# A change to a kernel

A Trainium2 kernel in Tile. Each change is traced through the code before it is run; then its result is given, and at the end why.

## The inputs

From the reference program:

~~~python
D_MODEL = 1024
BATCH = 1
SEQ = 512
DEPTH = 2
CTX_LEN = 256
GRID_W = 64
EPS = 1e-6
N_MOD = 9
D_FF = 2816
FNET_GROUPS = 4
FNET_GROUP_DIM = 128
FNET_DIM = FNET_GROUPS * FNET_GROUP_DIM
NA_HEADS = 8
NA_HEAD_DIM = 64
NA_DIM = NA_HEADS * NA_HEAD_DIM
NA_KH = 8
NA_KW = 16
AB_IN_DIM = FNET_DIM + 3 * NA_DIM
AB_OUT_DIM = FNET_DIM + NA_DIM
MLA_HEADS = 8
MLA_NOPE = 128
MLA_ROPE = 64
MLA_V = 128
MLA_Q_RANK = 384
MLA_KV_RANK = 128
MLA_IN_DIM = MLA_Q_RANK + MLA_KV_RANK + MLA_ROPE
ROPE_BASE = 10000.0
Q_BLOCK = 128
N_EVEN = (DEPTH + 1) // 2
N_ODD = DEPTH // 2
kernel_name = "hybrid_fnet_natten_mla_macaron_dit"
_drawn_inputs = setup_inputs
def setup_inputs(seed: int = 0) -> dict:
    key = jax.random.key(seed)
    ks = jax.random.split(key, 24)
    f32 = jnp.float32
    def nrm(k, shape, std):
        return jax.random.normal(k, shape, f32) * std
    return {
        "x": nrm(ks[0], (BATCH, SEQ, D_MODEL), 1.0),
        "c": nrm(ks[1], (BATCH, D_MODEL), 1.0),
        "ctx": nrm(ks[2], (BATCH, CTX_LEN, D_MODEL), 1.0),
        "c_ctx": nrm(ks[3], (D_MODEL,), 1.0),
        "ada_w": nrm(ks[4], (DEPTH, D_MODEL, N_MOD * D_MODEL), 0.5 * D_MODEL ** -0.5),
        "ada_b": nrm(ks[5], (DEPTH, N_MOD * D_MODEL), 0.02),
        "norm_g": 1.0 + nrm(ks[6], (DEPTH, 3, D_MODEL), 0.02),
        "ffn_w_gate": nrm(ks[7], (DEPTH, 2, D_MODEL, D_FF), D_MODEL ** -0.5),
        "ffn_w_up": nrm(ks[8], (DEPTH, 2, D_MODEL, D_FF), D_MODEL ** -0.5),
        "ffn_w_down": nrm(ks[9], (DEPTH, 2, D_FF, D_MODEL), D_FF ** -0.5),
        "ab_w_in": nrm(ks[10], (N_EVEN, D_MODEL, AB_IN_DIM), D_MODEL ** -0.5),
        "ab_rpb": nrm(ks[11], (N_EVEN, NA_HEADS, 2 * NA_KH - 1, 2 * NA_KW - 1), 0.1),
        "ab_w_out": nrm(ks[12], (N_EVEN, AB_OUT_DIM, D_MODEL), AB_OUT_DIM ** -0.5),
        "mla_w_in": nrm(ks[13], (N_ODD, D_MODEL, MLA_IN_DIM), D_MODEL ** -0.5),
        "mla_g_q": 1.0 + nrm(ks[14], (N_ODD, MLA_Q_RANK), 0.02),
        "mla_g_kv": 1.0 + nrm(ks[15], (N_ODD, MLA_KV_RANK), 0.02),
        "mla_w_uq": nrm(ks[16], (N_ODD, MLA_Q_RANK, MLA_HEADS * (MLA_NOPE + MLA_ROPE)), MLA_Q_RANK ** -0.5),
        "mla_w_uk": nrm(ks[17], (N_ODD, MLA_KV_RANK, MLA_HEADS * MLA_NOPE), MLA_KV_RANK ** -0.5),
        "mla_w_uv": nrm(ks[18], (N_ODD, MLA_KV_RANK, MLA_HEADS * MLA_V), MLA_KV_RANK ** -0.5),
        "mla_w_o": nrm(ks[19], (N_ODD, MLA_HEADS * MLA_V, D_MODEL), (MLA_HEADS * MLA_V) ** -0.5),
        "final_g": 1.0 + nrm(ks[20], (D_MODEL,), 0.02),
    }
def setup_inputs(seed=0):
    import zlib
    import numpy as np
    out = dict(_drawn_inputs(seed))
    spreads = {}
    factors = {'ctx': 2.76,
     'norm_g': 8.0,
     'ab_rpb': 8.0,
     'mla_g_q': 8.0,
     'mla_g_kv': 8.0,
     'final_g': 2.956}
    for name, (base, spread) in spreads.items():
        noise = np.random.default_rng([zlib.crc32(name.encode()), seed]).standard_normal(out[name].shape)
        drawn = base * np.exp(spread * noise) if base else spread * noise
        out[name] = __import__('jax').numpy.asarray(drawn.astype(out[name].dtype))
    for name, factor in factors.items():
        out[name] = (out[name] * factor).astype(out[name].dtype)
    return out
~~~

## The kernel

This version passes the check below. Parts that the changes do not touch are left out, as marked.

~~~python
from contextlib import ExitStack
import numpy as np
import concourse.bass as bass
import concourse.tile as tile
from concourse import mybir
from concourse.masks import make_identity
F32 = mybir.dt.float32
F32R = mybir.dt.float32r
AF = mybir.ActivationFunctionType
ALU = mybir.AluOpType
AX = mybir.AxisListType
P = 128
D = 1024
KD = D // P
SEQ = 512
CTX = 256
T = SEQ + CTX
FF = 2816
NF = FF // P
EPS = 1e-6
NEG = -1e30
LAT = (0, SEQ, 0)
CTXG = (SEQ, CTX, 1)
BOTH = (LAT, CTXG)
HALVES = ((0, 256, 0), (256, 256, 0))
NH = 260
NC = 130
def _program(tc, A, stages=None):
    nc = tc.nc
    es = ExitStack()
    PS = bass.MemoryType.PSUM
    def pool(name, bufs, stack=es, **kw):
        return stack.enter_context(tc.tile_pool(name=name, bufs=bufs, **kw))
# ... lines 34 to 38 left out
    ident = const.tile([P, P], F32, name="ident")
    make_identity(nc, ident)
    ones = const.tile([P, P], F32, name="ones")
    nc.vector.memset(ones, 1.0)
    eps = const.tile([P, 1], F32, name="eps")
    nc.vector.memset(eps, EPS)
    def cload(name, shape):
        t = const.tile(shape, F32, name="c_" + name)
        nc.scalar.dma_start(t, A[name])
        return t
    cond = cload("cond", [P, KD, 2])
    adab = cload("ada_b", [P, 2, 9 * KD, 2])
# ... lines 51 to 54 left out
    sc = const.tile([P, KD, 2], F32, name="sc")
    nc.scalar.activation(sc, cond, AF.Silu)
    sel = const.tile([P, KD, 4, 32], F32R, name="sel")
    nc.vector.memset(sel.bitcast(F32), 0.0)
    for q in range(4):
        nc.scalar.copy(sel[:, :, q, 0:2], sc)
        nc.vector.tensor_tensor(sel[:, :, q, 2:4], sc, sel[:, :, q, 0:2].bitcast(F32), op=ALU.subtract)
    onesel = const.tile([P, 2, 4, 32], F32R, name="onesel")
    nc.vector.memset(onesel.bitcast(F32), 0.0)
    for v in range(2):
        nc.scalar.copy(onesel[:, v, :, v:v + 1], ones[:, 0:4].rearrange("p (a b) -> p a b", b=1))
    xk = []
    for k in range(KD):
        xk.append(const.tile([P, T], F32, name=f"x{k}"))
        nc.scalar.dma_start(xk[k][:, 0:SEQ], A["xT"][k][:, 0:SEQ])
    for k in range(KD):
        nc.scalar.dma_start(xk[k][:, SEQ:T], A["xT"][k][:, SEQ:T])
    mod = [[const.tile([P, KD, 2], F32, name=f"mod{l}_{m}") for m in range(9)] for l in range(2)]
    amul = [[const.tile([P, KD, 2], F32, name=f"am{l}_{j}") for j in range(3)] for l in range(2)]
    def split(hi, lo, src):
        nc.scalar.copy(hi, src)
        nc.vector.tensor_tensor(lo, src, hi.bitcast(F32), op=ALU.subtract)
    def wload(src, cols=1024, pool=None):
        pool = pool or wp
        w = w32p.tile([P, 1024], F32, name="w32")
        nc.sync.dma_start(w[:, :cols], src)
        hi = pool.tile([P, 1024], F32R, name="whi", bufs=None if pool is wp else 2)
        lo = pool.tile([P, 1024], F32R, name="wlo", bufs=None if pool is wp else 2)
        split(hi[:, :cols], lo[:, :cols], w[:, :cols])
        return hi, lo
    def mod_done(l, m):
        j, kind = divmod(m, 3)
        if kind == 1:
            nc.vector.scalar_tensor_tensor(amul[l][j], mod[l][m], 1.0, ng[:, 3 * l + j],
                                           op0=ALU.add, op1=ALU.mult)
        if kind == 2 and j != 1:
            nc.vector.tensor_scalar(mod[l][m], mod[l][m], 0.5, None, op0=ALU.mult)
    def mod_spread(l, m, ps, ncol, tpool):
        t = tpool.tile([P, 1024], F32, name="gt")
        nc.vector.transpose(t, ps)
        tv = t.rearrange("p (n q j) -> p n q j", q=4, j=32)
        for q in range(4):
            r = slice(32 * q, 32 * q + 32)
            o = mod[l][m][r]
            nc.vector.tensor_tensor(o, tv[r, :, q, 0:2], adab[r, l, m * KD:(m + 1) * KD, :], op=ALU.add)
            if ncol == 4:
                nc.vector.tensor_tensor(o, o, tv[r, :, q, 2:4], op=ALU.add)
        mod_done(l, m)
    def gemv_first(ps_pool, tpool):
        for m in (1, 0):
            ps = ps_pool.tile([P, 1024], F32, name="bg")
            for k in range(KD):
                wh, wl = wload(A["ada_w"][0, k * P:(k + 1) * P, m * D:(m + 1) * D])
                st_ = sel[:, k].rearrange("p a b -> p (a b)")
                for half in range(2):
                    c = slice(half * 512, (half + 1) * 512)
                    nc.tensor.matmul(ps[:, c], st_, wh[:, c], start=(k == 0), stop=False)
                    nc.tensor.matmul(ps[:, c], st_, wl[:, c], start=False, stop=(k == KD - 1))
            mod_spread(0, m, ps, 4, tpool)
    def after(inst, dep):
        tc.add_manual_dep(inst.ins, dep.ins.name,
                          mybir.DependencyInfo(mybir.DependencyClass.NoSync, mybir.DependencyReason.DATA),
                          reason="order")
    def gemv(l, m, acc_pool, ps_pool, dep=None):
        acc = [acc_pool.tile([P, 1024], F32, name=f"gacc{v}") for v in range(2)]
        for k in range(KD):
            w = w32p.tile([P, 1024], F32, name="w32")
            nc.sync.dma_start(w, A["ada_w"][l, k * P:(k + 1) * P, m * D:(m + 1) * D])
            for v in range(2):
                if k == 0:
                    i = nc.vector.tensor_scalar(acc[v], w, sc[:, k, v:v + 1], None, op0=ALU.mult)
                    if dep is not None:
                        after(i, dep)
                else:
                    nc.vector.scalar_tensor_tensor(acc[v], w, sc[:, k, v:v + 1], acc[v],
                                                   op0=ALU.mult, op1=ALU.add)
        ps = ps_pool.tile([P, 1024], F32, name="bg")
        for v in range(2):
            hi = wp.tile([P, 1024], F32R, name="whi")
            lo = wp.tile([P, 1024], F32R, name="wlo")
            split(hi, lo, acc[v])
            st_ = onesel[:, v].rearrange("p a b -> p (a b)")
            for half in range(2):
                c = slice(half * 512, (half + 1) * 512)
                nc.tensor.matmul(ps[:, c], st_, hi[:, c], start=(v == 0), stop=False)
                nc.tensor.matmul(ps[:, c], st_, lo[:, c], start=False, stop=(v == 1))
        mod_spread(l, m, ps, 2, acc_pool)
    def rms_rows(srcs, n, dim, np_, sm, adder=None):
        adder = adder or nc.vector
        acc = np_.tile([P, 512], F32, name="acc")
        for i, s in enumerate(srcs):
            if i == 0:
                nc.scalar.activation(acc[:, :n], s, AF.Square)
            else:
                sq = np_.tile([P, 512], F32, name="sq")
                nc.scalar.activation(sq[:, :n], s, AF.Square)
                adder.tensor_tensor(acc[:, :n], acc[:, :n], sq[:, :n], op=ALU.add)
        nt = n // P
        pst = sm.tile([P, 512], F32, name="sm")
        for i in range(nt):
            nc.tensor.matmul(pst[:, i:i + 1], acc[:, i * P:(i + 1) * P], ones[:, 0:1], start=True, stop=True)
        st = tiny.tile([P, 12], F32, name="st")
        v, r, y = st[:, 0:nt], st[:, 4:4 + nt], st[:, 8:8 + nt]
        nc.vector.tensor_scalar(v, pst[:, 0:nt], 1.0 / dim, EPS, op0=ALU.mult, op1=ALU.add)
        nc.scalar.activation(r, pst[:, 0:nt], AF.Sqrt, scale=1.0 / dim, bias=eps)
        nc.vector.reciprocal(r, r)
        nc.vector.tensor_tensor(y, r, r, op=ALU.mult)
        nc.vector.tensor_tensor(y, y, v, op=ALU.mult)
        nc.vector.tensor_scalar(y, y, -0.5, 1.5, op0=ALU.mult, op1=ALU.add)
        nc.vector.tensor_tensor(r, r, y, op=ALU.mult)
        dg = np_.tile([P, 512], F32, name="dg", bufs=1)
        for i in range(nt):
            nc.vector.tensor_scalar(dg[:, i * P:(i + 1) * P], ident, st[:, 4 + i:5 + i], None, op0=ALU.mult)
        pb = sm.tile([P, 512], F32, name="sm")
        nc.tensor.matmul(pb[:, :n], ones, dg[:, :n], start=True, stop=True)
        return pb
    def norm(l, j, groups, hh, hl, np_, sm, adder=None):
        a = amul[l][j]
        sh = mod[l][3 * j]
        for (t0, n, v) in groups:
            pb = rms_rows([xk[k][:, t0:t0 + n] for k in range(KD)], n, D, np_, sm, adder)
            for k in range(KD):
                s = slice(t0, t0 + n)
                tmp = np_.tile([P, 512], F32, name="tmp")
                nc.vector.scalar_tensor_tensor(tmp[:, :n], xk[k][:, s], a[:, k, v:v + 1], pb[:, :n],
                                               op0=ALU.mult, op1=ALU.mult)
                nc.scalar.activation(hh[k][:, s], tmp[:, :n], AF.Identity, bias=sh[:, k, v:v + 1])
                last = nc.vector.scalar_tensor_tensor(hl[k][:, s], tmp[:, :n], sh[:, k, v:v + 1],
                                                      hh[k][:, s].bitcast(F32), op0=ALU.add, op1=ALU.subtract)
        return last
    def mm3(out, whi, wlo, xhi, xlo, first=True, last=True):
        nc.tensor.matmul(out, whi, xhi, start=first, stop=False)
        nc.tensor.matmul(out, whi, xlo, start=False, stop=False)
        nc.tensor.matmul(out, wlo, xhi, start=False, stop=last)
    def proj(ps, whi, wlo, hh, hl, groups, group_major=False):
        if group_major:
            order = [(k, g) for g in groups for k in range(KD)]
        else:
            order = [(k, g) for k in range(KD) for g in groups]
        for k, (t0, n, v) in order:
            c = slice(k * P, (k + 1) * P)
            s = slice(t0, t0 + n)
            mm3(ps[:, s], whi[:, c], wlo[:, c], hh[k][:, s], hl[k][:, s], k == 0, k == KD - 1)
    def down(acts, wts, gate, groups, sm):
        na = len(acts)
        for d in range(KD):
            c = slice(d * P, (d + 1) * P)
            pd = [sm.tile([P, 512], F32, name="sm") for _ in groups]
            for p, (t0, n, v) in zip(pd, groups):
                s = slice(t0, t0 + n)
                for i in range(na):
                    mm3(p[:, :n], wts[i][0][:, c], wts[i][1][:, c], acts[i][0][:, s], acts[i][1][:, s],
                        i == 0, i == na - 1)
                nc.vector.scalar_tensor_tensor(xk[d][:, s], p[:, :n], gate[:, d, v:v + 1], xk[d][:, s],
                                               op0=ALU.mult, op1=ALU.add)
    def hpool(stack):
        hp = pool("hp", 1, stack)
        hh = [hp.tile([P, T], F32R, name=f"hh{k}") for k in range(KD)]
        hl = [hp.tile([P, T], F32R, name=f"hl{k}") for k in range(KD)]
        return hh, hl
    def ffn(l, s, groups, parts, hooks=(), first=False):
        with ExitStack() as st:
            big = pool("big", 2, st, space=PS)
            sm = pool("sm", 4, st, space=PS)
            wx = pool("wx", 1, st)
            tp = pool("tp", 2, st)
            ap = pool("ap", 4, st)
            gp = pool("gp", 1, st)
            np_ = pool("np", 2, st)
            hh, hl = hpool(st)
            if first:
                gemv_first(big, gp)
            dep = norm(l, 2 * s, parts, hh, hl, np_, sm, nc.gpsimd)
            wi = 2 * l + s
            gate = mod[l][6 * s + 2]
            acts = {}
            hooks = dict(hooks)
            def act(i, pg, pu, grps):
                if i not in acts:
                    acts[i] = (ap.tile([P, T], F32R, name="ah"), ap.tile([P, T], F32R, name="al"))
                ah, al = acts[i]
                t0 = grps[0][0]
                n = sum(g[1] for g in grps)
                sl = slice(t0, t0 + n)
                sg = tp.tile([P, T], F32, name="sg")
                nc.scalar.activation(sg[:, :n], pg[:, sl], AF.Silu)
                a32 = tp.tile([P, T], F32, name="a32", bufs=1)
                nc.vector.tensor_tensor(a32[:, :n], sg[:, :n], pu[:, sl], op=ALU.mult)
                split(ah[:, sl], al[:, sl], a32[:, :n])
            def gu(i, g, u, grps):
                pg = big.tile([P, 1024], F32, name="bg")
                pu = big.tile([P, 1024], F32, name="bg")
                if i == 0:
                    for (t0, n, v) in parts:
                        for k in range(KD):
                            c = slice(k * P, (k + 1) * P)
                            sl = slice(t0, t0 + n)
                            for ps, w in ((pg, g), (pu, u)):
                                mm3(ps[:, sl], w[0][:, c], w[1][:, c], hh[k][:, sl], hl[k][:, sl],
                                    k == 0, k == KD - 1)
                else:
                    proj(pg, g[0], g[1], hh, hl, grps)
                    proj(pu, u[0], u[1], hh, hl, grps)
                act(i, pg, pu, grps)
            def dw(i):
                return wload(A["ffn_d"][wi, i])
            e1, e2 = NF - 2, NF - 1
            for i in range(NF - 1):
                for (l_, m_) in hooks.get(i, ()):
                    gemv(l_, m_, gp, big, dep)
                g = wload(A["ffn_gu"][wi, 0, i])
                u = wload(A["ffn_gu"][wi, 1, i])
                gu(i, g, u, groups if i < e1 else parts[:1])
                if i % 2 == 0 and i >= 2:
                    pr = (i - 2, i - 1)
                    down([acts.pop(f) for f in pr], [dw(f) for f in pr], gate, groups, sm)
            w1 = (g, u)
            w2 = (wload(A["ffn_gu"][wi, 0, e2], pool=wx), wload(A["ffn_gu"][wi, 1, e2], pool=wx))
            gu(e2, *w2, parts[:1])
            dws = [dw(e1), dw(e2)]
            down([acts[e1], acts[e2]], dws, gate, parts[:1], sm)
            gu(e1, *w1, parts[1:])
            gu(e2, *w2, parts[1:])
            down([acts[e1], acts[e2]], dws, gate, parts[1:], sm)
    def fnet_na():
        gate = mod[0][5]
        dq = [[dram.tile([P, T], F32, name=f"dq{c}_{i}") for i in range(2)] for c in range(4)]
        dk = [[dram.tile([P, T], F32, name=f"dk{c}_{i}") for i in range(2)] for c in range(4)]
# ... lines 283 to 286 left out
        with ExitStack() as s1:
            big = pool("big", 2, s1, space=PS)
            sm = pool("sm", 4, s1, space=PS)
            hh, hl = hpool(s1)
            with ExitStack() as s2:
                np_ = pool("np", 2, s2)
                norm(0, 1, BOTH, hh, hl, np_, sm, nc.gpsimd)
            with ExitStack() as s2:
                tb = pool("tb", 1, s2)
                ft = pool("ft", 1, s2)
                qp = pool("qp", 2, s2)
                cdh = tb.tile([P, 256], F32R, name="cdh")
                cdl = tb.tile([P, 256], F32R, name="cdl")
                cnh = tb.tile([P, 4, 2, NH], F32R, name="cnh")
                cnl = tb.tile([P, 4, 2, NH], F32R, name="cnl")
                cch = tb.tile([P, 2, 2, NC], F32R, name="cch")
                ccl = tb.tile([P, 2, 2, NC], F32R, name="ccl")
                def tload(hi, lo, src, cols):
                    w = w32p.tile([P, 1024], F32, name="w32")
                    nc.sync.dma_start(w[:, :cols], src)
                    split(hi, lo, w[:, :cols])
                def tables():
                    tload(cdh, cdl, A["t_cd"], 256)
                    for tt in range(4):
                        tload(cnh[:, tt].rearrange("p a b -> p (a b)"),
                              cnl[:, tt].rearrange("p a b -> p (a b)"), A["t_cn"][tt], 2 * NH)
                    tload(cch.rearrange("p t a b -> p (t a b)"), ccl.rearrange("p t a b -> p (t a b)"),
                          A["t_cc"], 4 * NC)
                def project(c, group_major=False):
                    w = wload(A["ab_in"][c])
                    p = big.tile([P, 1024], F32, name="bg")
                    proj(p, w[0], w[1], hh, hl, BOTH, group_major)
                    return p
                def qk(c, which):
                    pq = project(4 + 4 * which + c)
                    qh = qp.tile([P, T], F32R, name="qh")
                    ql = qp.tile([P, T], F32R, name="ql")
                    if which == 0:
                        nc.scalar.activation(qh, pq[:, :T], AF.Copy, scale=0.125)
                        nc.vector.scalar_tensor_tensor(ql, pq[:, :T], 0.125, qh.bitcast(F32),
                                                       op0=ALU.mult, op1=ALU.subtract)
                        for i, t in enumerate((qh, ql)):
                            tb_ = t.bitcast(F32)
                            nc.gpsimd.dma_start(dq[c][i][:, 0:384], tb_[:, 64:448])
                            nc.gpsimd.dma_start(dq[c][i][:, 384:448], tb_[:, 0:64])
                            nc.gpsimd.dma_start(dq[c][i][:, 448:768], tb_[:, 448:768])
                    else:
                        split(qh, ql, pq[:, :T])
                        for i, t in enumerate((qh, ql)):
                            nc.gpsimd.dma_start(dk[c][i], t.bitcast(F32))
                def fnet(pu):
                    uh = ft.tile([P, T], F32R, name="uh")
                    ul = ft.tile([P, T], F32R, name="ul")
                    split(uh, ul, pu[:, :T])
                    a32 = ft.tile([P, T], F32, name="a32")
                    for (base, nt, ch, cl, m, half) in ((0, 4, cnh, cnl, NH, 260), (SEQ, 2, cch, ccl, NC, 129)):
                        abh = ft.tile([P, 1024], F32R, name="abh")
                        abl = ft.tile([P, 1024], F32R, name="abl")
                        for t2 in range(nt // 2):
                            pab = sm.tile([P, 512], F32, name="sm")
# ... lines 347 to 352 left out
                        pq = [sm.tile([P, 512], F32, name="sm") for _ in range(2)]
# ... lines 354 to 358 left out
                        qs = ft.tile([P, NH], F32, name="qs")
                        nc.scalar.copy(qs[:, :m], pq[1][:, 0:m])
                        n = nt * P
                        nc.vector.tensor_tensor(a32[:, base:base + half], pq[0][:, 0:half], qs[:, 0:half],
                                                op=ALU.subtract)
                        rv = slice(259, 7, -1) if base == 0 else slice(127, 0, -1)
                        nc.vector.tensor_tensor(a32[:, base + half:base + n], pq[0][:, rv], qs[:, rv], op=ALU.add)
                    ah = ap.tile([P, T], F32R, name="ah")
                    al = ap.tile([P, T], F32R, name="al")
# ... lines 368 to 377 left out
            V = vp.tile([P, 6, 8, P], F32R, name="V")
            for half in range(2):
                wv = [wload(A["ab_v"][half, kk]) for kk in range(2)]
                for tp2 in range(3):
                    pv = sm.tile([P, 512], F32, name="sm")
                    for e in range(2):
                        tt = 2 * tp2 + e
                        ts_ = slice(tt * P, (tt + 1) * P)
                        for k in range(KD):
                            wh, wl = wv[k // 4]
                            cs = slice((k % 4) * 256, (k % 4 + 1) * 256)
                            mm3(pv[:, e * 256:(e + 1) * 256], hh[k][:, ts_], hl[k][:, ts_],
                                wh[:, cs], wl[:, cs], k == 0, k == KD - 1)
                    for e in range(2):
# ... lines 392 to 395 left out
        with ExitStack() as s3:
# ... lines 397 to 405 left out
            def stacks(c, e):
                hs = slice(64 * e, 64 * e + 64)
                q = kp.tile([P, T], F32R, name="qs")
                qb = q.bitcast(F32)
                nc.sync.dma_start(qb[hs], dq[c][0][hs])
                nc.sync.dma_start(qb[hi_h if e == 0 else lo_h], dq[c][1][hs])
                kt = kp.tile([P, T], F32R, name="kd")
                kb = kt.bitcast(F32)
                nc.sync.dma_start(kb[lo_h], dk[c][0][hs])
                nc.sync.dma_start(kb[hi_h], dk[c][0][hs])
                return q, kt
            def head(h, qs, qr, kd, kl, dst, o32):
                bt = np2.tile([P, 2, 256], F32, name="bt", bufs=2)
                nc.sync.dma_start(bt, A["na_bias"][h])
                pTh = pp.tile([P, 4, 512], F32R, name="pTh")
                pTl = pp.tile([P, 4, 512], F32R, name="pTl")
                kdc = kd[:, 0:SEQ].rearrange("p (c b) -> p c b", b=P)
                klc = kl[:, 0:SEQ].rearrange("p (c b) -> p c b", b=P)
                for b in range(4):
                    cs = slice(b, b + 2) if b < 3 else slice(0, 4, 3)
                    bs = slice(b * P, (b + 1) * P)
                    ps = ss.tile([P, 512], F32, name="ss")
# ... lines 428 to 431 left out
                    s = np2.tile([P, 256], F32, name="s")
# ... lines 433 to 439 left out
                    t = tiny.tile([P, 8], F32, name="t8")
# ... lines 441 to 443 left out
                    p = np2.tile([P, 512], F32, name="p")
# ... lines 445 to 449 left out
                    dg = np2.tile([P, P], F32, name="dg")
                    nc.vector.tensor_scalar(dg, ident, t[:, 6:7], None, op0=ALU.mult)
                    pt = tps.tile([P, 512], F32, name="tps")
# ... lines 453 to 456 left out
                ps = ss.tile([P, 512], F32, name="ss")
# ... lines 458 to 462 left out
                t = tiny.tile([P, 8], F32, name="t8")
                nc.vector.tensor_reduce(t[:, 0:2], ps.rearrange("p (b k) -> p b k", b=2), op=ALU.max, axis=AX.X,
                                        negate=True)
                p = np2.tile([P, 512], F32, name="p")
# ... lines 467 to 471 left out
                pt = tps.tile([P, 512], F32, name="tps")
                for b in range(2):
                    dg = np2.tile([P, P], F32, name="dg")
# ... lines 475 to 478 left out
                ch = pp.tile([P, 512], F32R, name="ch", bufs=1)
                cl = pp.tile([P, 512], F32R, name="cl", bufs=1)
                split(ch, cl, pt)
                po = pos.tile([P, 512], F32, name="po")
# ... lines 483 to 492 left out
                ot = op.tile([P, 512], F32, name="ot")
# ... lines 494 to 496 left out
                po = pos.tile([P, 512], F32, name="po")
# ... lines 498 to 501 left out
                ot = op.tile([P, 512], F32, name="ot")
                nc.scalar.copy(ot[dst, 0:256], po[64:128, 0:256])
                nc.vector.tensor_tensor(o32[dst, SEQ:T], po[0:64, 0:256], ot[dst, 0:256], op=ALU.add)
            def na_pair(c):
                kl = kp.tile([P, T], F32R, name="kl", bufs=2)
                o32 = op.tile([P, T], F32, name="o32")
                for e in range(2):
                    q, kt = stacks(c, e)
                    if e == 0:
                        nc.sync.dma_start(kl.bitcast(F32), dk[c][1])
                    hs = slice(64 * e, 64 * e + 64)
                    head(2 * c + e, q, hs, kt, kl, hs, o32)
                return o32
            def oact(o32):
                ah = ap.tile([P, T], F32R, name="ah")
                al = ap.tile([P, T], F32R, name="al")
                split(ah, al, o32)
                return ah, al
            def dwt(f0):
                return [wload(A["ab_out"][f0 + i]) for i in range(2)]
# ... lines 522 to 536 left out
    def mla():
# ... lines 538 to 540 left out
        with ExitStack() as st:
            cp = pool("cp", 1, st)
            kvh = cp.tile([P, T], F32R, name="kvh")
            kvl = cp.tile([P, T], F32R, name="kvl")
            krh = cp.tile([P, T], F32R, name="krh")
            krl = cp.tile([P, T], F32R, name="krl")
            cth = cp.tile([P, 6, P], F32R, name="cth")
            ctl = cp.tile([P, 6, P], F32R, name="ctl")
            sq_ = ExitStack()
            rp_ = pool("rcp", 1, sq_, side="right")
            cqh = [rp_.tile([P, SEQ], F32R, name=f"cqh{i}") for i in range(3)]
            cql = [rp_.tile([P, SEQ], F32R, name=f"cql{i}") for i in range(3)]
            cos = rp_.tile([P, SEQ], F32, name="cos")
            sin = rp_.tile([P, SEQ], F32, name="sin")
            nc.scalar.dma_start(cos, A["t_cos"])
            nc.scalar.dma_start(sin, A["t_sin"])
            def rope(dst, src, tp):
                shf = tp.tile([P, SEQ], F32, name="shf", bufs=1)
                nc.vector.stream_shuffle(shf, src, [*range(16, 32), *range(16)])
                nc.vector.tensor_tensor(shf, shf, sin, op=ALU.mult)
                nc.vector.tensor_tensor(dst, src, cos, op=ALU.mult)
                nc.vector.tensor_tensor(dst, dst, shf, op=ALU.add)
# ... lines 563 to 565 left out
            with ExitStack() as s1:
# ... lines 567 to 570 left out
                def zproj(c, grps, **kw):
                    w = wload(A["mla_in"][c])
                    p = big.tile([P, 1024], F32, name="bg")
                    proj(p, w[0], w[1], hh, hl, grps, **kw)
                    return p
                p = [zproj(i, (LAT,)) for i in range(2)]
                zq = [zp.tile([P, SEQ], F32, name=f"zq{i}") for i in range(3)]
# ... lines 578 to 581 left out
                kv32 = zp.tile([P, T], F32, name="kv32")
                nc.scalar.copy(kv32, pkv[:, :T])
                pr = zproj(4, BOTH)
                zr = zp.tile([P, T], F32, name="zr")
                nc.scalar.copy(zr, pr[:, :T])
                pb = rms_rows(zq, SEQ, 384, np_, sm, nc.gpsimd)
                for i in range(3):
                    tmp = np_.tile([P, 512], F32, name="tmp")
                    nc.vector.scalar_tensor_tensor(tmp, zq[i], gq[:, i:i + 1], pb, op0=ALU.mult, op1=ALU.mult)
                    split(cqh[i], cql[i], tmp)
                for (t0, n, v) in BOTH:
                    s = slice(t0, t0 + n)
                    pb = rms_rows([kv32[:, s]], n, 128, np_, sm)
                    nc.vector.scalar_tensor_tensor(kv32[:, s], kv32[:, s], gkv[:, 0:1], pb[:, :n],
                                                   op0=ALU.mult, op1=ALU.mult)
                split(kvh, kvl, kv32)
                kr32 = zp.tile([P, SEQ], F32, name="kr32")
# ... lines 599 to 601 left out
                ptk = big.tile([P, 1024], F32, name="bg")
# ... lines 603 to 610 left out
            with ExitStack() as s2:
                qp = pool("qp", 1, s2)
                def queries(c):
# ... lines 614 to 616 left out
                    pq = big.tile([P, 1024], F32, name="bg")
# ... lines 618 to 622 left out
                    qnh = qp.tile([P, 1024], F32R, name="qnh")
                    qnl = qp.tile([P, 1024], F32R, name="qnl")
# ... lines 625 to 627 left out
                    pr_ = sm.tile([P, 512], F32, name="sm")
# ... lines 629 to 631 left out
                    zr_ = qp.tile([P, SEQ], F32, name="zr_")
                    nc.scalar.copy(zr_, pr_)
                    r32 = qp.tile([P, SEQ], F32, name="r32")
                    rope(r32, zr_, qp)
                    qre = qa.tile([P, SEQ], F32R, name=f"qre{c}")
                    qro = qa.tile([P, SEQ], F32R, name=f"qro{c}")
                    nc.scalar.copy(qre[lo_h], r32[lo_h])
                    nc.scalar.copy(qro[hi_h], r32[hi_h])
                    nc.vector.tensor_tensor(qre[hi_h], r32[lo_h], qre[lo_h].bitcast(F32), op=ALU.subtract)
                    nc.vector.tensor_tensor(qro[lo_h], r32[hi_h], qro[hi_h].bitcast(F32), op=ALU.subtract)
                    qph = qa.tile([P, 1024], F32R, name=f"qph{c}")
                    qpl = qa.tile([P, 1024], F32R, name=f"qpl{c}")
                    for e in range(2):
                        cs = slice(e * P, (e + 1) * P)
                        es_ = slice(e * 512, (e + 1) * 512)
                        pqp = sm.tile([P, 512], F32, name="sm")
# ... lines 648 to 658 left out
            def attend(c):
                w = w32p.tile([P, 1024], F32, name="w32")
                nc.sync.dma_start(w[:, :256], A["mla_ukv"][c][:, 256:512])
                uvh = up.tile([P, 256], F32R, name="uvh")
                uvl = up.tile([P, 256], F32R, name="uvl")
# ... lines 664 to 666 left out
                for e in range(2):
                    qr = hi_h if e else lo_h
                    qs = qro if e else qre
                    ah = ap.tile([P, SEQ], F32R, name="ah")
                    al = ap.tile([P, SEQ], F32R, name="al")
                    for hb in range(2):
                        pTh = pp.tile([P, 6, 256], F32R, name="pTh")
                        pTl = pp.tile([P, 6, 256], F32R, name="pTl")
                        for b2 in range(2):
# ... lines 676 to 679 left out
                            ps = ss.tile([P, 1024], F32, name="ss")
                            for (t0, n, v) in BOTH:
                                s = slice(t0, t0 + n)
                                o = ps[:, s]
                                nc.tensor.matmul(o, qph[:, qc], kvh[:, s], start=True, stop=False)
                                nc.tensor.matmul(o, qph[:, qc], kvl[:, s], start=False, stop=False)
                                nc.tensor.matmul(o, qpl[:, qc], kvh[:, s], start=False, stop=False)
                                nc.tensor.matmul(o, qs[:, bs], krh[:, s], start=False, stop=False)
                                nc.tensor.matmul(o, qs[qr, bs], krl[qr, s], start=False, stop=True)
                            t = tiny.tile([P, 8], F32, name="t8")
                            nc.vector.tensor_reduce(t[:, 0:1], ps[:, :T], op=ALU.max, axis=AX.X)
                            nc.vector.tensor_scalar(t[:, 1:2], t[:, 0:1], -scale, None, op0=ALU.mult)
                            p = bp.tile([P, T], F32, name="p")
                            nc.scalar.activation(p, ps[:, :T], AF.Exp, bias=t[:, 1:2], scale=scale,
                                                 accum_out=t[:, 2:3])
                            nc.vector.reciprocal(t[:, 3:4], t[:, 2:3])
                            dg = bp.tile([P, P], F32, name="dg")
                            nc.vector.tensor_scalar(dg, ident, t[:, 3:4], None, op0=ALU.mult)
                            pt = tps.tile([P, 1024], F32, name="tps")
                            for i in range(6):
                                nc.tensor.matmul(pt[:, i * P:(i + 1) * P], p[:, i * P:(i + 1) * P], dg,
                                                 start=True, stop=True)
                            split(pTh[:, :, b2s], pTl[:, :, b2s], pt[:, :T].rearrange("p (a b) -> p a b", b=P))
                        po = sm.tile([P, 512], F32, name="sm")
                        for i in range(6):
                            mm3(po[:, 0:256], cth[:, i, :], ctl[:, i, :], pTh[:, i, :], pTl[:, i, :], i == 0, i == 5)
                        oh = bp.tile([P, 256], F32R, name="oh")
                        ol = bp.tile([P, 256], F32R, name="ol")
                        split(oh, ol, po[:, 0:256])
                        pv = sm.tile([P, 512], F32, name="sm")
# ... lines 710 to 713 left out
                    out.append((ah, al))
                return out
            for c in range(4):
                acts = attend(c)
                wts = [wload(A["mla_o"][2 * c + i]) for i in range(2)]
                if c < 3:
                    down(acts, wts, gate, (LAT,), sm)
                else:
                    for hv in HALVES:
                        down(acts, wts, gate, (hv,), sm)
    def final():
        with ExitStack() as st:
            sm = pool("sm", 4, st, space=PS)
            np_ = pool("np", 2, st)
            fp = pool("fp", 4, st)
            for (t0, n, v) in HALVES:
                sl = slice(t0, t0 + n)
                pb = rms_rows([xk[k][:, sl] for k in range(KD)], n, D, np_, sm, nc.gpsimd)
                for k in range(KD):
                    o = fp.tile([P, 512], F32, name="o")
                    nc.vector.scalar_tensor_tensor(o[:, :n], xk[k][:, sl], fg[:, k:k + 1], pb[:, :n],
                                                   op0=ALU.mult, op1=ALU.mult)
                    nc.sync.dma_start(A["out"][k][:, sl], o[:, :n])
    if stages and stages[0] != "f0":
        with ExitStack() as st:
            big = pool("big", 2, st, space=PS)
            gp = pool("gp", 1, st)
            for l in range(2):
                if any(x in stages for x in (("m0", "f1"), ("f2", "m1", "f3"))[l]):
                    for m in range(9):
                        gemv(l, m, gp, big)
    todo = stages or ("f0", "m0", "f1", "f2", "m1", "f3")
    if "f0" in todo:
        ffn(0, 0, BOTH, BOTH, {0: [(0, 2)], **{2 * i + 1: [(0, 2 + i)] for i in range(1, 7)}}, first=True)
    if "m0" in todo:
        fnet_na()
    if "f1" in todo:
        ffn(0, 1, BOTH, BOTH, {2 * i + 1: [(1, i)] for i in range(9)})
    if "f2" in todo:
        ffn(1, 0, BOTH, BOTH)
    if "m1" in todo:
        mla()
    if "f3" in todo:
        ffn(1, 1, (LAT,), HALVES)
    final()
    es.close()
def _perm(a):
    return a.reshape(8, 64, -1).transpose(1, 0, 2).reshape(512, -1)
def _tables():
    t = {}
    d = np.arange(128, dtype=np.float64)
    ang = 2 * np.pi * ((d[:, None] * d[None]) % 128) / 128
    t["t_cd"] = np.concatenate([np.cos(ang), np.sin(ang)], 1).astype(np.float32)
    tp = np.arange(512)
    nat = (tp % 8) * 64 + tp // 8
    ang = 2 * np.pi * ((nat[:, None] * nat[None, :NH]) % 512) / 512
    cn = np.stack([np.cos(ang), np.sin(ang)], 1) / 256.0
    t["t_cn"] = cn.reshape(4, 128, 2 * NH).astype(np.float32)
    n = np.arange(256)
    ang = 2 * np.pi * ((n[:, None] * np.arange(NC)[None]) % 256) / 256
    cc = np.stack([np.cos(ang), np.sin(ang)], 1) / np.sqrt(256.0 * 128.0)
    t["t_cc"] = cc.reshape(2, 128, 2 * NC).transpose(1, 0, 2).reshape(128, 4 * NC).astype(np.float32)
# ... lines 776 to 778 left out
    col = (nat % 64).astype(np.float32)
    ar = (row[:, None] * inv[None]).astype(np.float32)
    ac = (col[:, None] * inv[None]).astype(np.float32)
    ang = np.concatenate([ar, ar, ac, ac], 1).astype(np.float64)
    sgn = np.concatenate([-np.ones(16), np.ones(16), -np.ones(16), np.ones(16)])
# ... lines 784 to 786 left out
    t["t_sin"] = np.concatenate([sin, sin], 0)
    return t
def _na_bias(rpb):
    out = np.full((8, 128, 2, 256), NEG, np.float32)
    i = np.arange(128)
    ki = np.arange(256)
    for tb in range(2):
        if tb == 0:
            qc = 8 + i // 8
            kc = ki // 8
            start = qc - 8
        else:
            qc = np.where(i < 64, i // 8, 56 + (i - 64) // 8)
            kc = np.where(ki < 128, ki // 8, 48 + (ki - 128) // 8)
            start = np.where(i < 64, 0, 48)
        ro = (ki % 8)[None] - (i % 8)[:, None] + 7
        co = kc[None] - qc[:, None] + 15
        ok = (kc[None] >= start[:, None]) & (kc[None] < start[:, None] + 16)
        q, k = np.nonzero(ok)
        out[:, q, tb, k] = rpb[:, ro[q, k], co[q, k]]
    return out
def _colunits(w):
    r, c = w.shape
    return w.reshape(r // P, P, c // P, P).transpose(2, 1, 0, 3).reshape(c // P, P, r)
def _layout(i):
    A = {}
    f = {k: np.asarray(v, dtype=np.float32) for k, v in i.items()}
    x = np.concatenate([_perm(f["x"][0]), f["ctx"][0]], 0)
    A["xT"] = x.T.reshape(KD, P, T)
    A["cond"] = np.stack([f["c"][0].reshape(KD, P).T, f["c_ctx"].reshape(KD, P).T], -1)
    ab = f["ada_b"].reshape(2, 9 * KD, P).transpose(2, 0, 1)
# ... lines 818 to 824 left out
    A["ffn_gu"] = np.stack([np.stack([_colunits(f[n][l, s]) for n in ("ffn_w_gate", "ffn_w_up")])
                            for l in range(2) for s in range(2)])
    A["ffn_d"] = f["ffn_w_down"].reshape(4, NF, P, D)
    w = f["ab_w_in"][0]
    A["ab_in"] = _colunits(w[:, :1536])
# ... lines 830 to 843 left out
    A.update(_tables())
    return {k: np.ascontiguousarray(v) for k, v in A.items()}
def kernel(**inputs):
    import concourse.bacc as bacc
    from concourse.bass_utils import run_bass_kernel_spmd
    arrays = _layout(inputs)
    nc = bacc.Bacc("TRN2", target_bir_lowering=False, num_devices=1)
    A = {n: nc.dram_tensor("in_" + n, a.shape, F32, kind="ExternalInput").ap() for n, a in arrays.items()}
    A["out"] = nc.dram_tensor("out", (KD, P, SEQ), F32, kind="ExternalOutput").ap()
    with tile.TileContext(nc) as tc:
        _program(tc, A)
    r = run_bass_kernel_spmd(nc, [{"in_" + n: a for n, a in arrays.items()}], core_ids=[0])
    o = r.results[0]["out"].reshape(D, SEQ).T.reshape(64, 8, D).transpose(1, 0, 2).reshape(1, SEQ, D)
    return np.ascontiguousarray(o)
~~~

## The check

Each version is built for the chip and then run in the instruction-level simulator with its race detector on. The run must end, and the outputs must be finite and agree with the reference within bounds. A version can fail by a data race, a semaphore race, a deadlock, NaN or inf, wrong values, a read of memory that it has not written, or a refusal by the build. The simulator fills memory that was never written with NaN and refuses most reads of bytes that still belong to an earlier tile. Tile gives a tile its slot at its first write; tiles of one tag take their slots in the order in which the code first writes them, while other ready work may be reordered; a deadlock over slots is found when the kernel is built. The race detector takes semaphore waits and drains, with what follows from them, as order. Queue order serves between TensorE's matmuls and transposes, except in the row-tile case below; on another engine it does not order a compute instruction's write after an earlier compute instruction's read, whatever the distance. It also counts as data races, when nothing orders them, two engines on one PSUM bank and 32-partition quadrant, reads included; two matmuls from different row tiles of one tiling mode into one bank and quadrant; and two Pool instructions in which different Q7 cores both read or both write the same 16 partitions, the cores being counted from each operand's start partition. A wait on an engine's compute instruction covers its earlier compute instructions. Most reads of SBUF or PSUM bytes last written under another tensor's name are refused, padding included.

## Change 1, to the kernel above

~~~diff
--- before.py
+++ after.py
@@ -66,9 +66,9 @@
     xk = []
     for k in range(KD):
         xk.append(const.tile([P, T], F32, name=f"x{k}"))
-        nc.scalar.dma_start(xk[k][:, 0:SEQ], A["xT"][k][:, 0:SEQ])
-    for k in range(KD):
-        nc.scalar.dma_start(xk[k][:, SEQ:T], A["xT"][k][:, SEQ:T])
+    def xload(k, g):
+        sl = slice(g[0], g[0] + g[1])
+        nc.sync.dma_start(xk[k][:, sl], A["xT"][k][:, sl])
     mod = [[const.tile([P, KD, 2], F32, name=f"mod{l}_{m}") for m in range(9)] for l in range(2)]
     amul = [[const.tile([P, KD, 2], F32, name=f"am{l}_{j}") for j in range(3)] for l in range(2)]
     def split(hi, lo, src):
@@ -105,29 +105,26 @@
             ps = ps_pool.tile([P, 1024], F32, name="bg")
             for k in range(KD):
                 wh, wl = wload(A["ada_w"][0, k * P:(k + 1) * P, m * D:(m + 1) * D])
+                xload(k, LAT if m == 1 else CTXG)
                 st_ = sel[:, k].rearrange("p a b -> p (a b)")
                 for half in range(2):
                     c = slice(half * 512, (half + 1) * 512)
                     nc.tensor.matmul(ps[:, c], st_, wh[:, c], start=(k == 0), stop=False)
                     nc.tensor.matmul(ps[:, c], st_, wl[:, c], start=False, stop=(k == KD - 1))
             mod_spread(0, m, ps, 4, tpool)
-    def after(inst, dep):
-        tc.add_manual_dep(inst.ins, dep.ins.name,
-                          mybir.DependencyInfo(mybir.DependencyClass.NoSync, mybir.DependencyReason.DATA),
-                          reason="order")
-    def gemv(l, m, acc_pool, ps_pool, dep=None):
+    def gemv(l, m, acc_pool, ps_pool):
         acc = [acc_pool.tile([P, 1024], F32, name=f"gacc{v}") for v in range(2)]
         for k in range(KD):
             w = w32p.tile([P, 1024], F32, name="w32")
             nc.sync.dma_start(w, A["ada_w"][l, k * P:(k + 1) * P, m * D:(m + 1) * D])
             for v in range(2):
                 if k == 0:
-                    i = nc.vector.tensor_scalar(acc[v], w, sc[:, k, v:v + 1], None, op0=ALU.mult)
-                    if dep is not None:
-                        after(i, dep)
+                    nc.vector.tensor_scalar(acc[v], w, sc[:, k, v:v + 1], None, op0=ALU.mult)
                 else:
                     nc.vector.scalar_tensor_tensor(acc[v], w, sc[:, k, v:v + 1], acc[v],
                                                    op0=ALU.mult, op1=ALU.add)
+            if k < KD - 1:
+                yield
         ps = ps_pool.tile([P, 1024], F32, name="bg")
         for v in range(2):
             hi = wp.tile([P, 1024], F32R, name="whi")
@@ -139,6 +136,7 @@
                 nc.tensor.matmul(ps[:, c], st_, hi[:, c], start=(v == 0), stop=False)
                 nc.tensor.matmul(ps[:, c], st_, lo[:, c], start=False, stop=(v == 1))
         mod_spread(l, m, ps, 2, acc_pool)
+        yield
     def rms_rows(srcs, n, dim, np_, sm, adder=None):
         adder = adder or nc.vector
         acc = np_.tile([P, 512], F32, name="acc")
@@ -179,9 +177,8 @@
                 nc.vector.scalar_tensor_tensor(tmp[:, :n], xk[k][:, s], a[:, k, v:v + 1], pb[:, :n],
                                                op0=ALU.mult, op1=ALU.mult)
                 nc.scalar.activation(hh[k][:, s], tmp[:, :n], AF.Identity, bias=sh[:, k, v:v + 1])
-                last = nc.vector.scalar_tensor_tensor(hl[k][:, s], tmp[:, :n], sh[:, k, v:v + 1],
-                                                      hh[k][:, s].bitcast(F32), op0=ALU.add, op1=ALU.subtract)
-        return last
+                nc.vector.scalar_tensor_tensor(hl[k][:, s], tmp[:, :n], sh[:, k, v:v + 1],
+                                               hh[k][:, s].bitcast(F32), op0=ALU.add, op1=ALU.subtract)
     def mm3(out, whi, wlo, xhi, xlo, first=True, last=True):
         nc.tensor.matmul(out, whi, xhi, start=first, stop=False)
         nc.tensor.matmul(out, whi, xlo, start=False, stop=False)
@@ -212,7 +209,7 @@
         hh = [hp.tile([P, T], F32R, name=f"hh{k}") for k in range(KD)]
         hl = [hp.tile([P, T], F32R, name=f"hl{k}") for k in range(KD)]
         return hh, hl
-    def ffn(l, s, groups, parts, hooks=(), first=False):
+    def ffn(l, s, groups, parts, mods=(), first=False):
         with ExitStack() as st:
             big = pool("big", 2, st, space=PS)
             sm = pool("sm", 4, st, space=PS)
@@ -224,11 +221,15 @@
             hh, hl = hpool(st)
             if first:
                 gemv_first(big, gp)
-            dep = norm(l, 2 * s, parts, hh, hl, np_, sm, nc.gpsimd)
+            norm(l, 2 * s, parts, hh, hl, np_, sm, nc.gpsimd)
             wi = 2 * l + s
             gate = mod[l][6 * s + 2]
             acts = {}
-            hooks = dict(hooks)
+            def steps():
+                for (l_, m_) in mods:
+                    yield from gemv(l_, m_, gp, big)
+            pump = steps()
+            n_step = -(-len(mods) * KD // (NF - 3))
             def act(i, pg, pu, grps):
                 if i not in acts:
                     acts[i] = (ap.tile([P, T], F32R, name="ah"), ap.tile([P, T], F32R, name="al"))
@@ -260,17 +261,20 @@
                 return wload(A["ffn_d"][wi, i])
             e1, e2 = NF - 2, NF - 1
             for i in range(NF - 1):
-                for (l_, m_) in hooks.get(i, ()):
-                    gemv(l_, m_, gp, big, dep)
                 g = wload(A["ffn_gu"][wi, 0, i])
                 u = wload(A["ffn_gu"][wi, 1, i])
                 gu(i, g, u, groups if i < e1 else parts[:1])
+                if i > 0:
+                    for _ in range(n_step if i > 2 else KD // 2):
+                        next(pump, None)
                 if i % 2 == 0 and i >= 2:
                     pr = (i - 2, i - 1)
                     down([acts.pop(f) for f in pr], [dw(f) for f in pr], gate, groups, sm)
             w1 = (g, u)
             w2 = (wload(A["ffn_gu"][wi, 0, e2], pool=wx), wload(A["ffn_gu"][wi, 1, e2], pool=wx))
             gu(e2, *w2, parts[:1])
+            for _ in pump:
+                pass
             dws = [dw(e1), dw(e2)]
             down([acts[e1], acts[e2]], dws, gate, parts[:1], sm)
             gu(e1, *w1, parts[1:])
@@ -735,20 +739,24 @@
                                                    op0=ALU.mult, op1=ALU.mult)
                     nc.sync.dma_start(A["out"][k][:, sl], o[:, :n])
     if stages and stages[0] != "f0":
+        for k in range(KD):
+            xload(k, LAT)
+            xload(k, CTXG)
         with ExitStack() as st:
             big = pool("big", 2, st, space=PS)
             gp = pool("gp", 1, st)
             for l in range(2):
                 if any(x in stages for x in (("m0", "f1"), ("f2", "m1", "f3"))[l]):
                     for m in range(9):
-                        gemv(l, m, gp, big)
+                        for _ in gemv(l, m, gp, big):
+                            pass
     todo = stages or ("f0", "m0", "f1", "f2", "m1", "f3")
     if "f0" in todo:
-        ffn(0, 0, BOTH, BOTH, {0: [(0, 2)], **{2 * i + 1: [(0, 2 + i)] for i in range(1, 7)}}, first=True)
+        ffn(0, 0, BOTH, BOTH, [(0, m) for m in range(2, 9)], first=True)
     if "m0" in todo:
         fnet_na()
     if "f1" in todo:
-        ffn(0, 1, BOTH, BOTH, {2 * i + 1: [(1, i)] for i in range(9)})
+        ffn(0, 1, BOTH, BOTH, [(1, m) for m in range(9)])
     if "f2" in todo:
         ffn(1, 0, BOTH, BOTH)
     if "m1" in todo:
~~~

### Trace

1. The diff in order, without judgement.
 - x loads: sixteen `nc.scalar.dma_start` calls become `xload(k, g)` on `nc.sync`, into const tiles `x0..x7`, columns `g[0]:g[0]+g[1]`.
 - `gemv_first`: calls `xload` after each `wload`.
 - `after` and the `dep` argument go. `gemv` becomes a generator, with tags `gacc0`, `gacc1`, `w32`, `whi`, `wlo`, `bg`, `gt`.
 - `norm` no longer returns `last`.
 - `ffn`: `hooks` becomes `mods`, with `steps`, `pump`, `n_step`. Pumping comes after `gu`, with a final drain before `dws`.
 - Stage-only path: explicit x loads and exhausted generators.
 - The calls pass lists (0,2..8) and (1,0..8).

2. x loads. Who writes `xk` before its first read? `LAT` is (0,512,0) and gives columns 0:512. `CTXG` is (512,256,1) and gives 512:768. `gemv_first` runs `for m in (1, 0)`, so m=1, k=0..7 loads 0:512 of all eight tiles, and m=0 loads 512:768. Together they cover T=768 exactly, with no overlap. The first reader is `norm(l, 2 * s, parts, ...)`, whose `AF.Square` reads come after `gemv_first(big, gp)` in program order, so Tile's tracking gives each read a wait on its DMA. `first=True` is passed for f0, and `stages` is None in `kernel`, so the skipped stage block is not needed. Source and destination are both F32, so no cast is asked of an HWDGE queue. The Trainium skill ("DMA: Bandwidth & Descriptors") says the queue gives no completion order, only the full semaphore count does; nothing here relies on queue order, as both slices are disjoint and the readers wait. Covered.

3. Generator length. For k=0..6 there is a `yield`, seven in all. The eighth `next` resumes after k=6, runs k=7, the splits, eight matmuls and `mod_spread`, and stops at the final `yield`. So eight `next` calls finish one vector, and `yield from` carries the count on: call 9 resumes past the last yield and starts the next vector at k=0.

4. Is `mod[0][2]` ready for the first `down`? `gate = mod[l][6 * s + 2]` is `mod[0][2]` for f0. At i=0 nothing is pumped. At i=1, `n_step if i > 2 else KD // 2` gives 4, doing k=0..3. At i=2, 4 more: k=4..7 and `mod_spread(0,2)`, including the 0.5 factor. The pump stands above `if i % 2 == 0 and i >= 2`, so the first `down` reads a gate written earlier in code. Had the pump stood below, it would read unwritten bytes; it does not.

5. Rate for f0. `-(-len(mods) * KD // (NF - 3))` is -(-56 // 19) = 3. Eight calls are used by i=2; i=3..18 gives 16*3=48, total 56. At i=19 `next(pump, None)` returns after at most resuming past the last yield. `mod[0][3..8]` are thus written inside f0, before `fnet_na` uses 3, 4, 5 and before f1 uses 6, 7, 8 (gate `mod[0][8]`). `amul[0][1]` and `amul[0][2]` come from m=4 and m=7, also there.

6. Rate for f1. -(-72 // 19) = 4. Eight by i=2, then 16*4=64 for i=3..18, total 72: all nine `mod[1][m]` finished by i=18. Only layer 1 reads them, later. For f2 and f3 `mods=()`: `n_step` is 0, `next(pump, None)` on an empty generator returns None, and the drain does nothing. No generator is left suspended when the pools of `st` close.

7. Accumulators now live across several i. Could another tile take their slot? `gp` has bufs=1, with tags `gacc0`, `gacc1` and `gt`; no other code in `ffn` uses those names once `gemv_first` is done with `gt`. The next vector's `gacc0` gets its first write after the former's `split(hi, lo, acc[v])` in code, and waits for that release. Middle vector (0,5), calls 25..32: i=8 spends calls 24..26, i=9 27..29, i=10 30..32. The accumulation stays k=0..7 in order, on the same tile objects, with the same scale columns. Arithmetic is unchanged.

8. Slots of shared tags. In a pump step one `w32` tile is loaded and read within the step. In the closing step, `whi`/`wlo` tiles are taken after `gu(i)` has issued its last reads of g and u. Do g and u of i=20 stay live as `w1` under a pump? The counts in steps 5 and 6 end at i=18, so no gemv takes a wp slot at i=20 or in the drain. After i=20 only the unchanged `dw` and `dws` loads share wp with `w1`. The bufs of `wp` and `w32p` are left out, but the live count nowhere exceeds the old code's there: formerly both gemv pairs preceded g,u; now they follow g,u, whose readers are already earlier in code.

9. PSUM. `big` is 2 tiles of two banks, `sm` 4 of one: 8 banks. The order of `bg` is pg(i), pu(i), gemv's ps, pg(i+1). `act` reads pg and pu before the pump in code, so ps waits on those reads and needs nothing from a later instruction. Each half of ps is 512 fp32, one bank. First matmul `start=(v == 0)`, the rest accumulate; no other group opens in the bank. The transposing read precedes the release. No cycle shows.

10. The removed `after` edge. Was it guarding data? It was `NoSync` with reason "order", from the first `tensor_scalar` to the norm's last op. gemv reads `w` and `sc` and writes `gacc`, none touched by norm, and in f1 writes `mod[1][m]` while norm reads `mod[0]`. In f0 norm reads `mod[0][0]` and `amul[0][0]`, not 2..8. The edge guarded schedule only. With it gone, gemv may hoist into the norm, yet per-tag order holds and its `w32` tile comes after g and u of i=0 and 1, which depend on no later work.

11. Names. `last` and `after` have no printed user left. All `gemv` calls printed are iterated. Omitted lines are not guessed at. The `tensor_tensor` operands in `mod_spread` all start in partition `32*q`, as SBUF pairs in one quadrant.

12. Weighing. No place leads to a fault. The riskiest access is the first `down` reading `mod[0][2]` at i=2, closed by `KD // 2` at i=1 and i=2 ahead of `down`; next, gemv tiles competing with `w1`, closed by the pump ending at i=18. Forecast: this version should build and agree with the reference.

Verdict before the run: it passes the check (chance of passing: 90 in 100).

### Result

The version passed the check.

## Why change 1 passed

A near version read memory that it had not written, or went out of bounds:

~~~text
RuntimeError: Attempt to read data for sbuf tensor mod0_2_116 (id: 28) accessed memory that's uninitialized
~~~

From that version to this one:

~~~diff
--- before.py
+++ after.py
@@ -266,5 +266,5 @@
                 gu(i, g, u, groups if i < e1 else parts[:1])
                 if i > 0:
-                    for _ in range(n_step):
+                    for _ in range(n_step if i > 2 else KD // 2):
                         next(pump, None)
                 if i % 2 == 0 and i >= 2:
~~~

The place most easily broken is the first `down`, at i=2, which multiplies by `gate = mod[0][2]`. The earlier code ran the whole gemv for (0, 2) at i=0. Now `gemv` yields once per k, and `mod_spread`, which writes `mod[0][2]`, runs only within the eighth `next`.

For f0, `n_step` is ceil(7 * 8 / 19) = 3. The near version used `range(n_step)`, so i=1 and i=2 made 3 + 3 = 6 calls, reaching only k=0..5. `down` at i=2 then read a gate that nothing had written, and the message names `mod0_2_116` as uninitialized.

The passing line is `range(n_step if i > 2 else KD // 2)`. It makes 4 + 4 = 8 calls, and the pump stands above `down` in the body, so `mod_spread(0, 2)` comes first in code and Tile orders the read after the write. The rule comes from the check and the message: most reads of unwritten memory are refused, this one among them. The call counts come from the code.

The remaining counts also fit. i=3..18 makes 16 * 3 = 48 further calls, total 56 = 7 * 8. In f1, `n_step` is 4, giving 8 + 64 = 72 = 9 * 8, and `for _ in pump` would run any remainder.

The trace in hindsight. Step 4 decided it: it counted four calls at i=1 and four at i=2, placed `mod_spread(0,2)` before the first `down`, and saw that a late pump would read unwritten bytes. It did not try the count with `n_step` alone, which is how the near version failed. Steps 5 and 6 recount correctly to 56 and 72. Step 8 rested partly on the bufs of `wp` and `w32p`, which are left out. The result settles that no slot deadlock arises, and that dropping the `NoSync` edge of step 10 costs no correctness under this check. Speed and a chip run: not run.

To carry over. When a computation is split into generator steps spread over a loop, count the `next` calls made before the first consumer in code order, not only the total by the loop's end.
